# A change to a kernel

A Trainium2 kernel in raw Bass. Each change is traced through the code before it is run; then its result is given, and at the end why.

## The inputs

From the reference program:

~~~python
D_MODEL = 1024
BATCH = 1
SEQ = 256
DEPTH = 2
DEC_BATCH = 8
DEC_SEQ = 4
PAST_LEN = 256
PAGE_SIZE = 128
HEAD_DIM = 64
N_HEADS_A = D_MODEL // HEAD_DIM
MOBA_BLOCK = 256
MOBA_TOPK = 3
MOBA_QCHUNK = 128
DIL_GROUPS = ((128, 1), (512, 4), (2048, 16))
N_GROUPS_B = len(DIL_GROUPS)
N_HEADS_B = D_MODEL // (2 * HEAD_DIM)
W_MAX = max(w for w, _ in DIL_GROUPS)
ROT_DIM = HEAD_DIM // 4
ROPE_THETA = 500000.0
ATTN_SCALE = HEAD_DIM ** -0.5
D_FF = 2816
N_EXPERTS = 8
TOP_K = 2
D_FF_EXPERT = 3584
MOE_BLOCK = 128
N_A_LAYERS = DEPTH // 2
N_B_LAYERS = DEPTH - N_A_LAYERS
N_DENSE = (DEPTH + 1) // 2
N_MOE = DEPTH // 2
RMS_EPS = 1e-6
kernel_name = 'yoco_moba_dilated_moe_step'
~~~

The reference program's inputs, by name, type and shape:

~~~text
x_prompt: float32 [1, 256, 1024]
x_sample: float32 [8, 4, 1024]
cache_a_k: float32 [1, 20, 128, 16, 64]
cache_a_v: float32 [1, 20, 128, 16, 64]
cache_b_k: float32 [8, 256, 8, 64]
cache_b_v: float32 [8, 256, 8, 64]
page_table: int32 [8, 2]
norm_attn_a: float32 [1, 1024]
w_qkv_a: float32 [1, 1024, 3072]
qnorm_a: float32 [1, 64]
knorm_a: float32 [1, 64]
w_o_a: float32 [1, 1024, 1024]
norm_kv_b: float32 [1024]
w_kv_b: float32 [1024, 1024]
knorm_b: float32 [64]
norm_attn_b: float32 [1, 1024]
w_q_b: float32 [1, 1024, 1536]
qnorm_b: float32 [1, 64]
w_o_b: float32 [1, 512, 1024]
norm_ffn: float32 [2, 1024]
w_gu_dense: float32 [1, 1024, 5632]
w_down_dense: float32 [1, 2816, 1024]
w_router: float32 [1, 1024, 8]
w_gu_moe: float32 [1, 8, 1024, 7168]
w_down_moe: float32 [1, 8, 3584, 1024]
~~~

## The kernel

This version passes the check below. Parts that the changes do not touch are left out, as marked.

~~~python
import concourse.bass as bass
from concourse import mybir
from contextlib import ExitStack
F32 = mybir.dt.float32
F32R = mybir.dt.float32r
I32 = mybir.dt.int32
ALU = mybir.AluOpType
ACT = mybir.ActivationFunctionType
AXX = mybir.AxisListType.X
AXXY = mybir.AxisListType.XY
P = 128
D = 1024
# ... lines 13 to 48 left out
for _name, _n in (("ident", P), ("headsum", 32), ("headspread", P), ("featsum", P), ("cos", T), ("sin", T), ("before", P),
# ... lines 50 to 63 left out
def unit_jobs(units):
    jobs, of = [], []
    for kind, i in units:
        of.append(list(range(len(jobs), len(jobs) + (2 if kind == P_ else 1))))
        jobs += [(kind, 2 * i), (kind, 2 * i + 1)] if kind == P_ else [(kind, i)]
    return jobs, of
def build_program(nc, io):
    ctx = ExitStack()
    with ctx:
# ... lines 73 to 75 left out
        def sem(name):
            if name not in named:
                named[name] = ctx.enter_context(nc.semaphore(name))
            return named[name]
# ... lines 80 to 94 left out
        def con(name, rows=P):
            a, b = CONST[name]
            return cst[0:rows, a:b]
# ... lines 98 to 112 left out
        def attention(tag, nh, ng, nmask, off):
            b = dict(tag=tag, nh=nh, ng=ng, nj=nh // 2, nq=ng * nh // 2, w=nh * DH)
            b["units"], b["ps"] = off["units"], off["ps"]
            b["jobs"], b["of"] = unit_jobs(off["units"])
# ... lines 117 to 134 left out
            b["qblk"] = at(f"qblk_{tag}", off["qblk"], [P, ng * 4 * b["qrow"] + 32])
            b["p"] = at(f"p_{tag}", off["p"], [P, b["ps"], ng, 384])
# ... lines 137 to 159 left out
        A["score_banks"], A["pt_banks"], A["pv_banks"], A["s_bank"] = (0, 1, 7, 5), (2,), (3, 4), 6
        B["score_banks"], B["pt_banks"], B["pv_banks"], B["s_bank"] = (0, 1, 2, 5, 7), (3,), (4,), 6
        V_BANKS = (4, 6)
        def score_unit(b, k, g):
            t = next(i for i, js in enumerate(b["of"]) if k in js)
            first, n = b["of"][t][0], len(b["of"][t])
            return b["ng"] * first + n * g + k - first
        def score_bank(b, k, g):
            return b["score_banks"][score_unit(b, k, g) % len(b["score_banks"])]
        def masked_place(b, unit):
            return next(b["ng"] * k + g + 1 for k in range(len(b["jobs"])) for g in range(b["ng"]) if score_unit(b, k, g) == unit)
        def pt_bank(b, k):
            return ps[b["pt_banks"][k % len(b["pt_banks"])]]
        def pv_out(b, j):
            return ps[b["pv_banks"][j % len(b["pv_banks"])]][:, 0:SEQ]
# ... lines 175 to 178 left out
        def job_at(b, k):
            return b["jobs"][k] if 0 <= k < len(b["jobs"]) else ("", 0)
        def exped_count(b, k):
            return sum(2 if kind == P_ else 1 for kind, _ in b["jobs"][:k + 1])
        def scored_count(b, k):
            return b["ng"] * (k + 1)
        def sample_scored(b, z):
            return scored_count(b, b["jobs"].index((S_, z)))
# ... lines 187 to 227 left out
        psum = ctx.enter_context(nc.psum_tensor("psum", [P, 8, 512], F32))
        ps = [psum[:, i, :] for i in range(8)]
# ... lines 230 to 306 left out
        def key_load(eng, b, n, pages=None):
# ... lines 308 to 328 left out
        def query_block(eng, copy, b, gr):
            tg, nj, ng, groups = b["tag"], b["nj"], b["ng"], b["nj"] // 4
# ... lines 331 to 335 left out
            for g in range(ng):
# ... lines 337 to 434 left out
        def _(eng):
# ... lines 436 to 442 left out
            def cosine(b, r):
                eng.wait_ge(sem(f"gained_{b['tag']}"), r + 1)
                nc.gpsimd.tensor_tensor(b["dest"][r], b["gained"][r % 4], con("cos"), ALU.mult).then_inc(sem(f"waved_{b['tag']}"), 1)
            def sine(b, r):
                eng.wait_ge(sem(f"shuffled_{b['tag']}"), r + 1)
                nc.gpsimd.tensor_tensor(sq[:, 5 + r % 3], sq[:, 5 + r % 3], con("sin"), ALU.mult).then_inc(sem(f"waved_{b['tag']}"), 1)
# ... lines 449 to 459 left out
            def store_values(b, out):
                eng.wait_ge(sem(f"vtok_done_{b['tag']}"), b["nj"])
# ... lines 462 to 508 left out
            for i in range(NBLK + 1):
                eng.dma_start(whole(h_rows, i), zeros[:, :, :].rearrange("p r d -> p (r d)")).then_inc(sem("cleared"), 16)
            for i in range(NE, NBLK):
                eng.dma_start(whole(o_rows, i), zeros[:, :, :].rearrange("p r d -> p (r d)")).then_inc(sem("cleared"), 16)
            norm_add("norm_b", KD - 1)
            eng.wait_ge(sem("added_dn"), KD)
            eng.wait_ge(sem("out_stored"), 16)
            eng.wait_ge(sem("cleared"), 16 * (NBLK + 1 + OVER))
            eng.dma_start(B["mask"][:, :], io["mask_b"]).then_inc(sem("mask_loaded_b"), 16)
            for r in range(B["nrot"]):
                cosine(B, r)
                sine(B, r)
                if r == 12:
                    store_keys(B, io["bk"])
            eng.wait_ge(sem("gained_b"), B["nrot"])
            clear_queries(B)
            for n in (3, 4, 0, 1, 2):
                value_load(B, n)
            query_block(eng, nc.gpsimd.tensor_copy, B, 0)
            eng.wait_ge(sem("qblk_b"), 2)
            eng.wait_ge(pieces_split, B["pieces"] + (B["nrot"] + B["nv"]) // 2 + 2)
            new_keys(eng, nc.gpsimd.tensor_copy, B, 0)
            eng.wait_ge(sem("new_keys_b"), 1)
            eng.wait_ge(sem("normed_b"), B["nv"])
            eng.wait_ge(sem("spread_b"), B["nrot"])
            clear_probabilities(B)
            eng.wait_ge(sem("sblk_cleared"), 2)
            eng.wait_ge(pieces_used, PRE - SPL + 1)
            for n in (5, 6):
                value_load(B, n)
            def add_groups(k):
                kind, u = B["jobs"][k]
                p, w, tg = B["p"][:, k % B["ps"]], 384 if kind == P_ else T, "groups_added_b" if kind == P_ else "sample_groups_added_b"
                eng.wait_ge(sem("exped_b"), exped_count(B, k))
                for g in range(1, GB):
                    if g >= 2:
                        eng.wait_ge(sem("group_step"), (GB - 2) * k + g - 1)
                    ins = nc.gpsimd.tensor_tensor(p[:, 0, 0:w], p[:, 0, 0:w], p[:, g, 0:w], ALU.add)
                    ins.then_inc(sem("group_step" if g < GB - 1 else tg), 1)
            z1 = B["jobs"].index((S_, 1))
            z0 = B["jobs"].index((S_, 0))
            for k in range(len(B["jobs"])):
                if k == z0:
                    new_keys(eng, nc.gpsimd.tensor_copy, B, 1)
                    eng.wait_ge(sem("new_keys_b"), 2)
                    query_block(eng, nc.gpsimd.tensor_copy, B, 1)
                    eng.wait_ge(sem("qblk_b"), 3)
                add_groups(k)
                if k == z1 + 1:
                    for n in range(B["vring"], 2 * B["nj"]):
                        value_load(B, n)
            store_values(B, io["bv"])
            for k in range(1, KD):
                if k == 1:
                    eng.wait_ge(sem("norm_squared"), ROW_SQ + 1)
                else:
                    eng.wait_ge(sem("norm_added"), ROW_ADD + k - 1)
                eng.wait_ge(sem("norm_squared"), ROW_SQ + k + 1)
                nc.gpsimd.tensor_tensor(sq[:, 0], sq[:, 0], sq[:, k], ALU.add).then_inc(sem("norm_added"), 1)
            eng.wait_ge(sem("rows_ready"), 6)
            eng.wait_ge(sem("route_ready"), 2)
            for c in range(3):
                w = TB[c][1]
                for i in range(2):
                    nc.gpsimd.indirect_dma_start(h_flat, bass.IndirectOffsetOnAxis(ap=rowi[0:w, i, c:c + 1], axis=0),
                                                 htok[0:w, c, :], None).then_inc(sem("rows_moved"), 16)
            eng.wait_ge(sem("rows_moved"), 96)
            eng.wait_ge(sem("last_stored"), 16)
            for i in range(2):
                for c, (t0, w) in enumerate(TB):
                    nc.gpsimd.indirect_dma_start(mixed[i][0:w, c, :], None, o_flat,
                                                 bass.IndirectOffsetOnAxis(ap=rowi[0:w, 2 + i, c:c + 1], axis=0)).then_inc(sem("rows_moved"), 16)
            for b in "ab":
                eng.wait_ge(sem(f"k_stored_{b}"), 32)
                eng.wait_ge(sem(f"v_stored_{b}"), 32)
        @block.tensor
        def _(eng):
            eng.wait_ge(sem("warm_ready"), 1)
            for i in range(WARM):
                nc.tensor.matmul(ps[1 if i else 6][:, :], warm[:, 0:P], warm[:, :], start=True, stop=True)
# ... lines 589 to 594 stand in the diff
                else:
                    eng.wait_ge(sem("norm_squared"), k - POOL_SQ + 1)
                ins = nc.tensor.matmul(ps[7][:, 0:T], con("featsum"), sq[:, k], start=k == 0, stop=k == KD - 1)
                if k == KD - 1:
                    ins.then_inc(sem("norm_summed"), 1)
            def norm_total(tag, added):
                eng.wait_ge(sem("norm_added"), added)
                nc.tensor.matmul(ps[NORM_BANK[tag]][:, 0:T], con("featsum"), sq[:, 0], start=True, stop=True).then_inc(sem("norm_summed"), 1)
            def first_tile():
                eng.wait_ge(hi_ready, 1)
                for k in range(KD):
                    eng.wait_ge(sem("norm_lo_ready"), norm_count("norm_a", k))
                    nc.tensor.matmul(ps[0][:, 0:T], whi[:, 0, 2 * k * P:2 * k * P + P], hh[:, k], start=k == 0, stop=False)
                    nc.tensor.matmul(ps[0][:, 0:T], whi[:, 0, 2 * k * P:2 * k * P + P], hl[:, k], start=False, stop=False)
                take(0)
                for k in range(KD):
                    ins = nc.tensor.matmul(ps[0][:, 0:T], wlo[:, 0, 2 * k * P:2 * k * P + P], hh[:, k], start=False, stop=k == KD - 1)
                ins.then_inc(tile_sem(tiles_a, 0), 1)
                eng.wait_ge(sem("const_loaded"), 32)
            def project(b, tiles, sources):
                nrot, nt = b["nrot"], b["nrot"] + b["nv"]
                fresh = set()
                for m in range(nt + 2):
                    if m == 0 and b is A:
                        first_tile()
                        fresh.add("norm_a")
                    elif m < nt:
                        if m % 2 == 0:
                            take(b["pieces"] + m // 2)
                        if m >= 4:
                            if m - 4 < nrot:
                                eng.wait_ge(sem(f"gained_{b['tag']}"), m - 3)
                            else:
                                eng.wait_ge(sem(f"normed_{b['tag']}"), m - 3 - nrot)
                        elif b is B:
                            eng.wait_ge(sem("added_dn"), m + 5)
                        name, xh, xl = sources(m)
                        piece = b["pieces"] + m // 2
                        for k in range(KD):
                            if name not in fresh:
                                eng.wait_ge(sem("norm_lo_ready"), norm_count(name, k))
                            c = (k * 2 + m % 2) * P
                            ins = three(ps[m % 4][:, 0:T], whi[:, piece % SPL, c:c + P], wlo[:, piece % SPL, c:c + P],
                                        xh[:, k], xl[:, k], k == 0, k == KD - 1)
                        fresh.add(name)
                        ins.then_inc(tile_sem(tiles, m), 1)
                        if m == 1 and b is B:
                            norm_total("norm_b", 2 * KD - 2)
                    if m % 4 == 0 and 1 <= m // 4 <= nrot // 4:
                        g = m // 4 - 1
                        eng.wait_ge(sem(f"tile_squared_{b['tag']}"), m)
                        if g >= 1:
                            eng.wait_ge(sem(f"head_step_{b['tag']}"), floored_count(g - 1))
                        for c in range(4):
                            ins = nc.tensor.matmul(ps[4][32 * c:32 * c + 32, 0:T], con("headsum"), sq[:, (4 * g + c) % 5], start=True, stop=True)
                        ins.then_inc(sem(f"head_summed_{b['tag']}"), 1)
                    if m % 2 == 1 and 0 <= m - 7 < nrot:
                        r = m - 7
                        eng.wait_ge(sem(f"head_step_{b['tag']}"), factor_count(r // 4))
                        if r >= 2:
                            eng.wait_ge(sem(f"finished_{b['tag']}"), r)
                        for i, bank in enumerate((ps[5], ps[7])):
                            c = 32 * ((r + i) % 4)
                            nc.tensor.matmul(bank[:, 0:T], cst[c:c + 32, slice(*CONST["headspread"])], b["rs"][c:c + 32, 1], start=True, stop=True)\
                                .then_inc(sem(f"spread_{b['tag']}"), 1)
                    if nrot + 2 <= m < nt:
                        turn_values(b, m - nrot - 2)
            def turn_values(b, v):
                tg = b["tag"]
                eng.wait_ge(sem(f"normed_{tg}"), v + 1)
                if v < 2:
                    eng.wait_ge(sem(f"head_step_{tg}"), floored_count(3))
                else:
                    eng.wait_ge(sem(f"vtok_done_{tg}"), v - 1)
                for t0, n in TB:
                    ins = nc.tensor.transpose(ps[V_BANKS[v % 2]][0:n, t0:t0 + P], b["vT"][:, v, t0:t0 + n], con("ident"))
                ins.then_inc(sem(f"vtok_turned_{tg}"), 1)
            def attend(b):
                tg, nj, ng = b["tag"], b["nj"], b["ng"]
                nt = b["nrot"] + b["nv"]
                out_bank = ps[b["s_bank"]]
                def bank_free(k, g):
                    u, ring = score_unit(b, k, g), len(b["score_banks"])
                    if u < ring:
                        bank = b["score_banks"][u]
# ... lines 680 to 683 left out
                    elif ng == 1:
                        eng.wait_ge(sem(f"exped_{tg}"), exped_count(b, u - ring))
                    else:
                        eng.wait_ge(sem(f"masked_{tg}"), masked_place(b, u - ring))
                def pair_scores(ks, j):
                    eng.wait_ge(sem(f"finished_{tg}"), b["nrot"] - nj + j + 1)
                    for g in range(ng):
# ... lines 691 to 699 left out
                def sample_scores(k, z):
                    eng.wait_ge(sem(f"keys_loaded{z}"), b["group_landed"])
                    eng.wait_ge(sem(f"new_keys_{tg}"), z + 1)
                    eng.wait_ge(sem(f"qblk_{tg}"), z // (nj // 4) + 2)
                    for g in range(ng):
                        bank_free(k, g)
                        for s in range(4):
                            for c in range(4):
                                at_ = (4 * g + s) * b["qrow"] + 32 * (4 * z % nj + c)
                                ins = nc.tensor.matmul(ps[score_bank(b, k, g)][32 * c:32 * c + 32, 0:T].rearrange("p (b n) -> p b n", n=32), b["qblk"][:, at_:at_ + 32],
                                                       b["keys"][(4 * z + s) % b["kring"]][:, :, c, :], start=s == 0, stop=s == 3)
                        ins.then_inc(sem(f"scored_{tg}"), 1)
                def turn_probs(k, kind):
                    if ng == 1:
                        eng.wait_ge(sem(f"probs_{tg}"), k + 1)
                    else:
                        kinds = [x for x, _ in b["jobs"][:k + 1]]
                        if kind == S_:
                            eng.wait_ge(sem(f"sample_groups_added_{tg}"), kinds.count(kind))
                        eng.wait_ge(sem(f"sample_probs_{tg}" if kind == S_ else f"probs_{tg}"), kinds.count(kind))
                    if k == 0:
                        eng.wait_ge(sem(f"normed_{tg}"), b["nv"])
                        eng.wait_ge(sem(f"vtok_done_{tg}"), nj)
                    ring = len(b["pt_banks"])
                    if k >= ring:
                        eng.wait_ge(sem(f"pt_copied_{tg}"), k - ring + 1)
                    bank, p = pt_bank(b, k), b["p"][:, k % b["ps"], 0]
                    for c in range(2):
                        nc.tensor.transpose(bank[:, c * P:(c + 1) * P], p[:, c * P:(c + 1) * P], con("ident"))
                    w = P if kind == P_ else NSAMP
                    nc.tensor.transpose(bank[0:w, 2 * P:3 * P], p[:, 2 * P:2 * P + w], con("ident")).then_inc(sem(f"pt_turned_{tg}"), 1)
                def pair_values(ks, j):
                    eng.wait_ge(sem(f"pt_copied_{tg}"), ks[1] + 1)
                    if j == 0:
                        eng.wait_ge(sem(f"normed_{tg}"), b["nv"])
                        eng.wait_ge(sem(f"vtok_done_{tg}"), nj)
                    if j >= len(b["pv_banks"]):
                        eng.wait_ge(sem(f"o_copied_{tg}"), j - len(b["pv_banks"]) + 1)
                        eng.wait_ge(sem(f"o_low_{tg}"), j - len(b["pv_banks"]) + 1)
                    for c, t0, n in ((0, 0, 2 * P), (1, P, P)):
                        for i in range(2):
                            h = 2 * j + i
                            ins = nc.tensor.matmul(pv_out(b, j)[64 * i:64 * i + 64, t0:t0 + n], b["vtok"][:, c, h * DH:(h + 1) * DH],
                                                   b["pt"][:, h % 4, 2 * P * c:2 * P * c + n], start=c == 0, stop=c == 1)
                            if c == 1:
                                ins.then_inc(sem(f"pv_done_{tg}"), 1)
                def sample_values(k, z):
                    j0 = 4 * z % nj
                    eng.wait_ge(sem(f"pt_copied_{tg}"), k + 1)
                    if z >= 1:
                        eng.wait_ge(sem(f"so_copied_{tg}"), z)
                    eng.wait_ge(sem(f"vraw_loaded{z}"), b["group_landed"])
                    for c in range(4):
                        nc.tensor.matmul(out_bank[32 * c:32 * c + 32, 0:P], b["spn"][0:NSAMP, 32 * c:32 * c + 32],
                                         b["vtok"][0:NSAMP, 2, (j0 + c) * P:(j0 + c + 1) * P], start=True, stop=False)
                    for s in range(4):
                        n = 4 * z + s
                        slot = n % b["vring"]
                        for half in range(2):
                            for c in range(4):
                                at_ = 2 * P * s + P * half + 32 * c
                                ins = nc.tensor.matmul(out_bank[32 * c:32 * c + 32, 0:P], b["sblk"][:, at_:at_ + 32],
                                                       b["vraw"][slot][:, half, c * P:(c + 1) * P], start=False, stop=s == 3 and half == 1)
                        ins.then_inc(sem(f"spv_done_{tg}"), 1)
                pick = con("ident").rearrange("p (j s h q) -> p h s j q", j=4, s=4, h=2)
                def pick_rows(z):
                    eng.wait_ge(sem("so_scaled"), b["z0"] + z + 1)
                    for r in range(2):
                        ins = nc.tensor.matmul(out_bank[64 * r:64 * r + 64, 0:64].rearrange("p (s j q) -> p s j q", s=4, j=4),
                                               b["pvs"][:, 64 * r:64 * r + 64], pick[:, r], start=True, stop=True)
                    ins.then_inc(sem("picked"), 1)
                n, lag = len(b["units"]), 1 if ng == 1 else 2
                turn_values(b, nj - 2)
                if ng > 1:
                    turn_values(b, nj - 1)
                for t in range(n + lag + 2):
                    kind, i = unit_at(b, t)
                    if kind == P_:
                        pair_scores(jobs_of(b, t), i)
                    elif kind == S_:
                        sample_scores(jobs_of(b, t)[0], i)
                    if t == 0 and ng == 1:
                        turn_values(b, nj - 1)
# ... lines 783 to 788 stand in the diff
                    if kind2 == P_:
                        pair_values(jobs_of(b, t - lag - 1), i2)
                    elif kind2 == S_:
                        sample_values(jobs_of(b, t - lag - 1)[0], i2)
# ... lines 793 to 798 stand in the diff
                if part == 0:
                    eng.wait_ge(sem("router_scaled"), 1)
                eng.wait_ge(sem("added_wob"), 4 * part + 4)
                for c in range(4):
                    ins = nc.tensor.matmul(ps[6][32 * c:32 * c + 32, 0:T], rwg[:, 4 * part + c], xT[:, 4 * part + c], start=part == 0, stop=part == 1)
                if part == 1:
                    ins.then_inc(sem("routed"), 1)
            def residual(p0, tiles, tag, b, early=False):
                kn, xh, xl, tg = b["nj"], b["ohi"], b["olo"], b["tag"]
                per, groups = tiles[1], kn // 4
                first = 4 * (groups - 1)
                for m in range(2) if early else range(KD):
                    if early:
                        eng.wait_ge(sem(f"exped_{tg}"), exped_count(b, max(k for k in range(len(b["jobs"])) if score_bank(b, k, 0) == m)))
                    if m % per == 0:
                        take(p0 + m // per)
                    if m >= 4:
                        eng.wait_ge(sem(f"added_{tag}"), m - 3)
                    s = (p0 + m // per) % SPL
                    for k in range(first) if early else range(first if m < 2 else 0, kn):
                        if m == 0:
                            eng.wait_ge(sem(f"o_low_{tg}"), k + 1)
                            eng.wait_ge(sem(f"so_copied_{tg}"), groups + k // 4 + 1)
                        c = (k * per + m % per) * P
                        ins = three(ps[m % 4][:, 0:T], whi[:, s, c:c + P], wlo[:, s, c:c + P], xh[:, k], xl[:, k],
                                    k == 0, k == kn - 1)
                    if not early:
                        ins.then_inc(tile_sem(tiles, m), 1)
                    if tag == "wob" and m == 5:
                        router(0)
            for k in range(KD):
                norm_sum("norm_a", k)
            project(A, tiles_a, lambda m: ("norm_a", hh, hl))
            attend(A)
            residual(P_WO, tiles_wo, "wo", A)
            take(P_GU)
            take(P_GU + 1)
            for k in range(KD):
                eng.wait_ge(sem("norm_lo_ready"), norm_count("norm_f", k))
                for t in range(4):
                    slot, c = (P_GU + t // 2) % SPL, (k * 2 + t % 2) * P
                    ins = three(ps[4 + t][:, 0:T], whi[:, slot, c:c + P], wlo[:, slot, c:c + P], hh[:, k], hl[:, k], k == 0, k == KD - 1)
                    if k == KD - 1:
                        ins.then_inc(tile_sem(tiles_gu, t), 1)
            norm_total("norm_f", KD - 1)
            for i in range(1, GU_P // 2):
                for part in range(2):
                    pc = P_GU + 2 * i + part
                    take(pc)
                    if i >= 2 and part == 0:
                        eng.wait_ge(sem("gated"), 2 * (i - 1))
                    if i == 1 and part == 1:
                        eng.wait_ge(sem("norm_root"), NORMS["norm_f"] + 1)
                    for s in range(2):
                        bank = ps[4 * ((i + 1) % 2) + 2 * part + s]
                        for k in range(KD):
                            c = (k * 2 + s) * P
                            ins = three(bank[:, 0:T], whi[:, pc % SPL, c:c + P], wlo[:, pc % SPL, c:c + P], hh[:, k], hl[:, k],
                                        k == 0, k == KD - 1)
                        ins.then_inc(tile_sem(tiles_gu, 4 * i + 2 * part + s), 1)
            for m in range(KD):
                for part in range(2):
                    pc = P_DN + 2 * m + part
                    take(pc)
                    if m < 4 and part == 0:
                        if m == 0:
                            eng.wait_ge(sem("gated"), KF - 2)
                    elif part == 0:
                        eng.wait_ge(sem("added_dn"), m - 3)
                    for k in range(11):
                        kk = 11 * part + k
                        if m == 0:
                            eng.wait_ge(sem("act_lo"), kk + 1)
                        ins = three(ps[m % 4][:, 0:T], whi[:, pc % SPL, k * P:(k + 1) * P], wlo[:, pc % SPL, k * P:(k + 1) * P],
                                    gh[:, kk], gl[:, kk], kk == 0, kk == KF - 1)
                    ins.then_inc(pieces_used, 1)
            project(B, tiles_b, lambda m: ("norm_b2", hh2, hl2) if 4 <= m < 16 else ("norm_b", hh, hl))
            attend(B)
            residual(P_WOB, tiles_wob, "wob", B)
            def turn_rows(src, bank, i):
                half, c = i % 2, i // 2
                t0, w = TB[c]
                for u in range(4):
                    ins = nc.tensor.transpose(ps[bank][0:w, u * P:(u + 1) * P], src[:, 4 * half + u, t0:t0 + w], con("ident"))
                return ins
            def turn_gained(i):
                if i == 0:
                    eng.wait_ge(sem("x_gained"), KD)
                turn_rows(hn, HN_BANK[i], i).then_inc(sem("gained_turned"), 1)
            def turn_raw(i):
                eng.wait_ge(sem("rows_ready"), (2, 3, 4, 5, 6, 6)[i])
                if i == 5:
                    eng.wait_ge(sem("route_ready"), 1)
                turn_rows(xT, X_BANK[i], i).then_inc(sem("x_turned"), 1)
            router(1)
            turn_gained(0)
            turn_gained(1)
            eng.wait_ge(sem("logits_copied"), 1)
            for c, (t0, w) in enumerate(TB):
                ins = nc.tensor.matmul(ps[7][0:w, 8 * c:8 * c + 8], lg[:, t0:t0 + w], con("fold"), start=True, stop=True)
            ins.then_inc(sem("logits_turned"), 1)
            eng.wait_ge(sem("norm_added"), ROW_ADD + KD - 1)
            for c, (t0, w) in enumerate(TB):
                ins = nc.tensor.matmul(ps[5][0:w, c:c + 1], sq[:, 0, t0:t0 + w], con("ones")[:, 0:1], start=True, stop=True)
# ... lines 903 to 908 stand in the diff
                    wd = TB[d][1]
                    tri = con("before" if d == c else "ones", wd)[:, 0:w]
                    ins = nc.tensor.matmul(ps[7][0:w, 32 + 8 * c:40 + 8 * c], tri, sel[0:wd, 0, 8 * d:8 * d + 8], start=d == 0, stop=d == c)
            for d in range(3):
# ... lines 913 to 920 stand in the diff
                for c, (t0, w) in enumerate(TB):
                    if c == 2:
                        eng.wait_ge(sem("y_added"), 2)
                    for r in range(NG):
                        for j in range(4):
                            row = slice(32 * j, 32 * j + 32)
                            ins = nc.tensor.matmul(ps[j + 4 * (c % 2)][0:w, 0:256], pmt4[row, r, t0:t0 + w],
                                                   out_rows[row, r, :], start=r == 0, stop=r == NG - 1)
                    ins.then_inc(sem("scattered"), 1)
            def one_hot_turn(r):
                if r == 0:
                    eng.wait_ge(sem("one_hot"), 2)
                if r == 2:
                    eng.wait_ge(sem("pmt_copied"), 1)
                for c, (t0, w) in enumerate(TB):
                    ins = nc.tensor.transpose(ps[(6, 7, 6)[r]][:, t0:t0 + w], pm4[0:w, c, r, :], con("ident", w)[:, 0:w])
                ins.then_inc(sem("one_hot_turned"), 1)
            def gather():
                eng.wait_ge(sem("one_hot"), 1)
                for c, (t0, w) in enumerate(TB):
                    eng.wait_ge(sem("rows_ready"), 2 * c + 2)
                    for r in range(NG):
                        for j in range(4):
                            ins = nc.tensor.matmul(ps[FIRST_BANKS[r // 2]][32 * j:32 * j + 32, 256 * (r % 2):256 * (r % 2) + 256],
                                                   pm[0:w, c, 32 * r:32 * r + 32], htok[0:w, c, 256 * j:256 * j + 256],
                                                   start=c == 0 and r != 1, stop=c == 2, skip_group_check=r < 2)
                ins.then_inc(sem("rows_gathered"), 1)
            def take_expert(n, q):
                before = PRE // RAW if q % RING < RAW else 0
                eng.wait_ge(exp_loaded[q % RING], 16 * (PER // RING) * n + 16 * (before + q // RING + 1))
            def gate_or_up(n, q):
                half, part, k = q // 16, q // 8 % 2, q % 8
                wd = HALF_W[half]
                take_expert(n, q)
                for r in range(NG):
                    for j in range(4):
                        ins = nc.tensor.matmul(ps[NG * part + r][32 * j:32 * j + 32, 0:wd], xg[:, r, 32 * k:32 * k + 32],
                                               wexp[:, q % RING, wd * j:wd * j + wd], start=k == 0, stop=k == KD - 1)
                ins.then_inc(pieces_used, 1)
            def expert_begin(n):
                eng.wait_ge(sem("xg_ready"), n + 1)
                for q in range(8):
                    gate_or_up(n, q)
            def expert(n, last=False):
                for q in range(8, EXP_GU):
                    if q == 8:
                        eng.wait_ge(sem("x_rows"), 6)
                    if q == 16:
                        eng.wait_ge(sem("silu_done"), 6 * n + NG)
                    if q == 24:
                        eng.wait_ge(sem("gated_up"), 6 * n + NG)
                    gate_or_up(n, q)
                    if last and q == 8:
                        eng.wait_ge(sem("out_copied"), n + 1)
                        one_hot_turn(0)
                        one_hot_turn(1)
                    if last and q == 11:
                        one_hot_turn(2)
                kk = 0
                for dq in range(EXP_DN):
                    q = EXP_GU + dq
                    take_expert(n, q)
                    if dq == 0:
                        eng.wait_ge(sem("act_ready"), 6 * n + NG)
                        eng.wait_ge(sem("out_copied"), n + 1)
                        if last:
                            eng.wait_ge(sem("pmt_copied"), NG)
                    for k in range(DN_CHUNKS[dq]):
                        if kk == 16:
                            eng.wait_ge(sem("act_ready"), 6 * n + 2 * NG)
                        for r in range(NG):
                            for j in range(4):
                                ins = nc.tensor.matmul(ps[6 + r // 2][32 * j:32 * j + 32, 256 * (r % 2):256 * (r % 2) + 256], act[:, r, 32 * kk:32 * kk + 32],
                                                       wexp[:, q % RING, k * D + 256 * j:k * D + 256 * j + 256],
                                                       start=kk == 0 and r != 1, stop=kk == KE - 1, skip_group_check=r < 2)
                        kk += 1
                    ins.then_inc(pieces_used, 1)
            gather()
            for i in range(2, 6):
                turn_raw(i)
# ... lines 1001 to 1017 left out
        def _(eng):
# ... lines 1019 to 1025 left out
            eps = con("eps")
# ... lines 1027 to 1054 left out
            def copy_values(b, v):
# ... lines 1056 to 1061 left out
                nc.scalar.activation(b["vtok"][0:NSAMP, 2, v * P:(v + 1) * P], bank[0:NSAMP, 2 * P:3 * P], ACT.Copy)\
                    .then_inc(sem(f"vtok_done_{tg}"), 1)
            def attend(b):
                tg, nj, ng = b["tag"], b["nj"], b["ng"]
                def copy_probs(k, kind, u):
                    eng.wait_ge(sem(f"pt_turned_{tg}"), k + 1)
                    if kind == P_:
                        if u >= 4:
                            eng.wait_ge(sem(f"pv_done_{tg}"), u - 3)
                        nc.scalar.activation(b["pt"][:, u % 4, :], pt_bank(b, k)[:, 0:384], ACT.Copy).then_inc(sem(f"pt_copied_{tg}"), 1)
# ... lines 1072 to 1077 left out
                    nc.scalar.activation(b["spn"][0:NSAMP, :], pt_bank(b, k)[0:NSAMP, 2 * P:3 * P], ACT.Copy)
                    nc.scalar.activation(blk, pt_bank(b, k)[:, 0:2 * P].rearrange("p (k s x) -> p s k x", s=4, x=8), ACT.Copy)\
                        .then_inc(sem(f"pt_copied_{tg}"), 1)
                def exp(k, kind, u):
                    if k >= b["ps"] and ng == 1:
                        eng.wait_ge(sem(f"pt_turned_{tg}"), k - b["ps"] + 1)
                    p = b["p"][:, k % b["ps"]]
                    s0 = score_bank(b, k, 0)
                    src = psum[:, s0:s0 + 1, :] if ng == 1 else p
# ... lines 1087 to 1110 left out
                def output_high(j):
                    eng.wait_ge(sem(f"pv_done_{tg}"), 2 * j + 2)
                    nc.scalar.activation(b["ohi"][:, j, 0:SEQ], pv_out(b, j), ACT.Copy).then_inc(sem(f"o_copied_{tg}"), 1)
                def exp_job(k):
                    exp(k, *b["jobs"][k])
                def copy_job(k):
                    copy_probs(k, *b["jobs"][k])
# ... lines 1118 to 1125 left out
                if ng > 1:
                    copy_values(b, nj - 1)
                for t in range(len(b["units"]) + 5):
                    now = jobs_of(b, t)
                    kind4, i4 = unit_at(b, t - 4)
                    if ng == 1:
# ... lines 1132 to 1145 left out
                    else:
                        prompts = [k for k in jobs_of(b, t - 1) if b["jobs"][k][0] == P_]
                        before = jobs_of(b, t - 2)
                        for k in prompts[0:1]:
                            normalise(k, b["jobs"][k][1])
# ... lines 1151 to 1159 left out
                        for k in prompts[1:2]:
                            normalise(k, b["jobs"][k][1])
# ... lines 1162 to 1221 left out
            nc.scalar.activation(mst[0:NSAMP, 2, 1:2], ps[5][0:NSAMP, 2:3], ACT.Sqrt, bias=con("eps", NSAMP), scale=1.0 / D).then_inc(sem("column_ready"), 1)
# ... lines 1223 to 1266 left out
            nc.scalar.activation(mst[:, :, 4], mst[:, :, 3], ACT.Exp).then_inc(sem("column_ready"), 1)
# ... lines 1268 to 1284 left out
        def _(eng):
# ... lines 1286 to 1346 left out
            def attend(b):
                tg, nj, ng = b["tag"], b["nj"], b["ng"]
                groups = nj // 4
                eng.wait_ge(sem(f"mask_loaded_{tg}"), 16)
                def masked_max(k, u):
                    st = b["st"][:, u % 4]
                    if ng > 1 and k >= b["ps"]:
                        eng.wait_ge(sem(f"pt_turned_{tg}"), k - b["ps"] + 1)
                    for g in range(ng):
                        eng.wait_ge(sem(f"scored_{tg}"), score_unit(b, k, g) + 1)
                        for i, (lo, hi) in enumerate(((0, P), (P, 384))):
                            at_ = ps[score_bank(b, k, g)][:, lo:hi]
                            out = at_ if ng == 1 else b["p"][:, k % b["ps"], g, lo:hi]
                            ins = V.tensor_tensor_reduce(out=out, in0=at_, in1=b["mask"][:, 384 * g + lo:384 * g + hi], scale=1.0,
                                                         scalar=-3.0e38, op0=ALU.add, op1=ALU.max, accum_out=st[:, ng * i + g:ng * i + g + 1])
                        ins.then_inc(sem(f"masked_{tg}"), 1)
                    eng.wait_ge(sem(f"masked_{tg}"), scored_count(b, k))
                    V.tensor_reduce(st[:, 8:10], st[:, 0:2 * ng].rearrange("p (a g) -> p a g", g=ng), AXX, ALU.max, negate=True)                        .then_inc(sem(f"maxed_{tg}"), 1)
                def probabilities(k, u):
# ... lines 1366 to 1368 left out
                    if ng > 1:
# ... lines 1370 to 1375 left out
                def sample_max(k, z):
                    st, gr = b["sst"][:, z % 2], z // groups
                    if ng == 1:
                        eng.wait_ge(sem(f"scored_{tg}"), score_unit(b, k, 0) + 1)
                        bank = ps[score_bank(b, k, 0)]
                        V.tensor_tensor(bank[:, PAST:T], bank[:, PAST:T], b["mask"][:, 384 + NSAMP * gr:384 + NSAMP * (gr + 1)], ALU.add)\
                            .then_inc(sem(f"masked_{tg}"), 1)
                        eng.wait_ge(sem(f"masked_{tg}"), scored_count(b, k))
                        V.tensor_reduce(st[:, 4:5], bank[:, 0:T], AXX, ALU.max, negate=True).then_inc(sem(f"smaxed_{tg}"), 1)
                    else:
                        if k >= b["ps"]:
                            eng.wait_ge(sem(f"pt_turned_{tg}"), k - b["ps"] + 1)
                        for g in range(ng):
                            eng.wait_ge(sem(f"scored_{tg}"), score_unit(b, k, g) + 1)
                            at_ = ps[score_bank(b, k, g)][:, 0:T]
                            m0 = 384 * ng + T * (ng * gr + g)
                            V.tensor_tensor_reduce(out=b["p"][:, k % b["ps"], g, 0:T], in0=at_, in1=b["mask"][:, m0:m0 + T], scale=1.0, scalar=-3.0e38,
                                                   op0=ALU.add, op1=ALU.max, accum_out=st[:, g:g + 1]).then_inc(sem(f"masked_{tg}"), 1)
                        eng.wait_ge(sem(f"masked_{tg}"), scored_count(b, k))
                        V.tensor_reduce(st[:, 4:5], st[:, 0:ng], AXX, ALU.max, negate=True).then_inc(sem(f"smaxed_{tg}"), 1)
                def sample_probs(k, z):
                    st = b["sst"][:, z % 2]
                    eng.wait_ge(sem(f"exped_{tg}"), exped_count(b, k))
                    V.reciprocal(st[:, 8:9], st[:, 6:7]).then_inc(sem(f"sample_probs_{tg}" if ng > 1 else f"probs_{tg}"), 1)
# ... lines 1400 to 1406 left out
                def prompt_low(j):
# ... lines 1408 to 1410 left out
                    V.tensor_tensor(b["olo"][:, j, 0:SEQ], pv_out(b, j), b["ohi"][:, j, 0:SEQ].bitcast(F32), ALU.subtract)\
                        .then_inc(sem(f"o_low_{tg}"), 1)
                def max_job(k):
                    kind, u = b["jobs"][k]
                    (masked_max if kind == P_ else sample_max)(k, u)
                def probs_job(k):
                    kind, u = b["jobs"][k]
# ... lines 1418 to 1429 left out
                for t in range(len(b["units"]) + 5):
                    now, before = jobs_of(b, t), jobs_of(b, t - 1)
                    low = unit_at(b, t - (3 if ng == 1 else 4))
                    kind4, i4 = unit_at(b, t - 4)
                    if ng == 1:
# ... lines 1435 to 1536 left out
            iota = con("expert").rearrange("p (c e) -> p c e", e=NE)
# ... lines 1538 to 1547 left out
            eng.wait_ge(sem("column_ready"), 1)
# ... lines 1549 to 1560 left out
            def one_hot(e):
                for c, (t0, w) in enumerate(TB):
                    ins = V.tensor_scalar(pm[0:w, c, :], con("slots", w), pslot[0:w, c, e:e + 1], None, ALU.is_equal)
                ins.then_inc(sem("one_hot"), 1)
            def one_hot_last():
                for c, (t0, w) in enumerate(TB):
                    for r in range(NG):
                        ins = V.tensor_scalar(pm4[0:w, c, r, :].rearrange("p (j s) -> p j s", j=4),
                                              con("slots", w)[:, 32 * r:32 * r + 32].unsqueeze(1).to_broadcast([w, 4, 32]),
# ... lines 1570 to 1605 left out
            V.scalar_tensor_tensor(out=ovf[:, 3, 0:NE], in0=starts, scalar=float(CAP), in1=con("extra"), op0=ALU.mult, op1=ALU.add)
            V.tensor_tensor(s3(10), pslot[:, :, :], con("row0").rearrange("p (c e) -> p c e", e=NE), ALU.add)
# ... lines 1608 to 1629 left out
            eng.wait_ge(sem("column_ready"), 2)
# ... lines 1631 to 1684 left out
def constants():
# ... lines 1686 to 1691 left out
    put("ident", np.eye(P))
# ... lines 1693 to 1743 left out
    return tuple(np.where(m, 0.0, NEG).astype(np.float32) for m in (ma, mb))
# ... lines 1745 to 1793 left out
~~~

## The check

Each version is built for the chip and then run in the instruction-level simulator with its race detector on. The run must end, and the outputs must be finite and agree with the reference within bounds. A version can fail by a data race, a semaphore race, a deadlock, NaN or inf, wrong values, a read of memory that it has not written, or a refusal by the build. The simulator fills memory that was never written with NaN and refuses most reads of bytes that still belong to an earlier tile. The race detector takes semaphore waits and drains, with what follows from them, as order. Queue order serves between TensorE's matmuls and transposes, except in the row-tile case below; on another engine it does not order a compute instruction's write after an earlier compute instruction's read, whatever the distance. It also counts as data races, when nothing orders them, two engines on one PSUM bank and 32-partition quadrant, reads included; two matmuls from different row tiles of one tiling mode into one bank and quadrant; and two Pool instructions in which different Q7 cores both read or both write the same 16 partitions, the cores being counted from each operand's start partition. A wait on an engine's compute instruction covers its earlier compute instructions. Most reads of SBUF or PSUM bytes last written under another tensor's name are refused, padding included.

## Change 1, to the kernel above

~~~diff
--- before.py
+++ after.py
@@ -589,6 +589,9 @@
             eng.wait_ge(sem("sum_loaded"), 16)
             def take(p):
                 eng.wait_ge(pieces_split, p + 1)
+            def idle_products(out, n):
+                for i in range(n):
+                    nc.tensor.matmul(out, con("ident"), con("ident"), start=True, stop=True)
             def norm_sum(tag, k):
                 if k < POOL_SQ:
                     eng.wait_ge(sem("x_squared"), k + 1)
@@ -783,6 +786,8 @@
                     if t == n and ng == 1:
                         residual(P_WO, tiles_wo, "wo", b, True)
                     kind1, i1 = unit_at(b, t - lag)
+                    if ng > 1 and (t == 1 or t > n):
+                        idle_products(pt_bank(b, 0)[:, 384:512], 3)
                     for k in jobs_of(b, t - lag)[0:1]:
                         turn_probs(k, kind1)
                     kind2, i2 = unit_at(b, t - lag - 1)
@@ -793,6 +798,8 @@
                     kind3, i3 = unit_at(b, t - lag - 2)
                     if kind3 == S_:
                         pick_rows(i3)
+                    if ng > 1 and t > n:
+                        idle_products(pt_bank(b, 0)[:, 384:512], 3)
                     for k in jobs_of(b, t - lag)[1:2]:
                         turn_probs(k, kind1)
             def router(part):
@@ -903,6 +910,7 @@
             ins.then_inc(sem("rows_summed"), 1)
             for i in range(2, 6):
                 turn_gained(i)
+            idle_products(ps[5][:, 256:384], 1)
             eng.wait_ge(sem("chosen"), 1)
             for c, (t0, w) in enumerate(TB):
                 for d in range(c + 1):
@@ -913,8 +921,10 @@
                 wd = TB[d][1]
                 ins = nc.tensor.matmul(ps[7][:, 56:64], con("ones", wd), sel[0:wd, 0, 8 * d:8 * d + 8], start=d == 0, stop=d == 2)
             ins.then_inc(sem("placed"), 1)
+            idle_products(ps[5][:, 256:384], 3)
             turn_raw(0)
             turn_raw(1)
+            idle_products(ps[5][:, 256:384], 1)
             def scatter():
                 eng.wait_ge(sem("pmt_copied"), NG)
                 eng.wait_ge(sem("last_copied"), 2)
~~~

### Trace

1. The hunks in order.
- Hunk 1 defines `idle_products(out, n)`, which issues n TensorE matmuls ident × ident with `start=True, stop=True` and no wait or increment.
- Hunk 2 adds, for `ng > 1` (B) and `t == 1 or t > n`, three products into `pt_bank(b, 0)[:, 384:512]`, which is bank 3, before the first `turn_probs`.
- Hunk 3 adds three more there for `t > n`, after `pick_rows` and before the second `turn_probs`.
- Hunk 4 adds one product into `ps[5][:, 256:384]` after `turn_gained(2..5)` and before `chosen`.
- Hunk 5 adds three into the same place after `placed`, and one after `turn_raw(1)`.

2. Operands. `con("ident")` is [128,128] in SBUF, already an operand of transposes on this engine. The output is 128 fp32 columns of one bank over four quadrants, and 384:512 ends at the bank's 2 KiB. Both engine and memory are legal. `start=True` clears the has_written bits of the bank. Does that break a sum in bank 3? Bank 3 receives only transposes during B's attend, and they do not accumulate. This closes.

3. B's shape. `nq=ng * nh // 2` and `nj=nh // 2`; B has 8 heads, so nj = 4. The jobs are four P_ units of two jobs and S_ units z = 0, 1, giving n = 6 units and 10 jobs. Which unit is last? Pool executes `if k == z1 + 1` to load the remaining values, so some job must follow S_ 1. New keys set 1 is built at z0 and needed by z = 1, so z0 comes before z1. The last unit is therefore P_, with jobs 8 and 9. lag = 2 and t runs 0 to 9.

4. Trip t = 1. Bank 3 last held projection tiles m = 3, 7, ..., 19. Have their readers finished? `turn_values(b, nj - 1)` runs before the loop and waits `normed_b >= v + 1` = 4, the last value tile. Earlier tiles were covered by the m - 4 waits. No probabilities have been turned yet. The projection side closes on those waits.

5. Trip t = 7 (first with t > n). The first `idle_products` precedes `turn_probs(8)` and its wait `pt_copied_b >= k - ring + 1` = 8, with ring = 1. Preceding values calls waited only for the copies of units up to 3. Nothing printed certainly waits for the copy of unit 4, because t = 6 turned it and then did only `pair_values`/`sample_values` of unit 3 and, if that is an S_ unit, `pick_rows` of unit 2. A pick might bring an indirect order through `so_scaled`, whose increment stands in lines left out, so a firmer case is needed.

6. Trip t = 7 to t = 8. At the end of t = 7, `for k in jobs_of(b, t - lag)[1:2]` turns job 9: three transposes into bank 3, the last with `pt_turned_b` reaching 10. At t = 8 `unit_at(b, 8)` gives no scores, the early `residual` needs `ng == 1`, and the next TensorE instructions are the three idle products into bank 3. There is no wait between them.

7. The other side. ScalarE's `copy_probs(9)` does `eng.wait_ge(sem(f"pt_turned_{tg}"), k + 1)` and then reads `pt_bank(b, k)[:, 0:384]` over 128 partitions of bank 3. It starts once the transpose completes. Does TensorE wait for `pt_copied_b` = 10 before writing? That wait belongs to `pair_values` of unit 5, which comes after the idle products at t = 8. Read and write are unordered. Do disjoint columns (0:384 against 384:512) help? The Trainium skill's PSUM page says that two engines collide by bank × quadrant, disjoint columns included, so they do not.

8. The tail. The `rows_summed` matmuls write `ps[5][0:w, c:c+1]`, and ScalarE's Sqrt reads `ps[5][0:NSAMP, 2:3]`. Hunk 4's product writes bank 5 before `eng.wait_ge(sem("chosen"), 1)`, and `turn_gained(2..5)` contains no wait. The lines just before the Sqrt are left out, but it needs the sum, and nothing printed orders that read before the product. This is a second likely conflict. Hunk 5's products come after `chosen`; their remaining readers are in lines left out.

9. Weighing. No semaphore count changes, so no deadlock or semaphore race arises, and the idle columns hold finite numbers that no printed line reads. Step 7's conflict needs no unusual schedule: the wait is absent whatever the timing, and a race detector that counts bank and quadrant should report it, or the similar pair at t = 7. The forecast is a data race on PSUM bank 3 in B's attention tail.

Verdict before the run: it fails with a data race (chance of passing: 4 in 100).

### Result

The version failed with a data race.

~~~text
PsumBankConflict: PSUM bank conflict (core 0): Activation READ(psum) and the earlier PE WRITE(psum) both use PSUM bank 3, partitions 0-31, and nothing orders them: the earlier instruction is PE instruction #3542 and engine Activation is only synchronized with PE instructions through #3539.
Prior Instruction I-6745 :  PE Matmult out=[dt.float32@psum_set+1920:[[4096, 128], [1, 128]]] in=[dt.float32@cst_set:[[1517, 128], [1, 128]], dt.float32@cst_set:[[1517, 128], [1, 128]]] start_tensor_calc=True stop_tensor_calc=True tile_size=(128, 128) tile_position=(0, 0) 
Current Instruction I-15666 : ACT Activation wait:S[pv_done_b]>=2 out=[dt.float32@pt_b_103_set+384:[[1536, 128], [1, 384]]] in=[dt.float32@psum_set+1536:[[4096, 128], [1, 384]], 0, 1, 0] func=ActivationFunctionType.Copy  update:S[pt_copied_b]++1
~~~

## Trying a fix

Step 5 reached this place and step 9 named it: the read into `pt_b+384` is u = 5, job 7 of unit 4. The wait `pv_done_b` >= 2 is its `u - 3`. ACT is ordered through PE #3539, likely that job's last transpose; #3542 is an idle product at t = 7.

~~~diff
--- before.py
+++ after.py
@@ -788,4 +788,6 @@
                     kind1, i1 = unit_at(b, t - lag)
                     if ng > 1 and (t == 1 or t > n):
+                        if t > n:
+                            eng.wait_ge(sem(f"pt_copied_{tg}"), sum(len(js) for js in b["of"][:t - lag]))
                         idle_products(pt_bank(b, 0)[:, 384:512], 3)
                     for k in jobs_of(b, t - lag)[0:1]:
@@ -800,4 +802,5 @@
                         pick_rows(i3)
                     if ng > 1 and t > n:
+                        eng.wait_ge(sem(f"pt_copied_{tg}"), sum(len(js) for js in b["of"][:t - lag]) + len(jobs_of(b, t - lag)[0:1]))
                         idle_products(pt_bank(b, 0)[:, 384:512], 3)
                     for k in jobs_of(b, t - lag)[1:2]:
@@ -911,4 +914,5 @@
             for i in range(2, 6):
                 turn_gained(i)
+            eng.wait_ge(sem("column_ready"), 1)
             idle_products(ps[5][:, 256:384], 1)
             eng.wait_ge(sem("chosen"), 1)
~~~

The first wait asks for 8 copies at t = 7 and 10 later; the second asks for 9, then 10. Each count is one that the following turn or `pair_values` needs anyway, so no deadlock arises in the attention. `column_ready` >= 1 puts the Sqrt of bank 5 before hunk 4's product. The risk lies in left-out lines: ScalarE work ahead of that Sqrt could need a later TensorE instruction, or `X_BANK` could give bank 5 to `turn_raw(0)` or `turn_raw(1)`. Chance of passing: 77 in 100.

The patched version passed the check.

The run confirms that the version passes with the three waits; it was not run on a chip. The attention waits order ScalarE's copies before the products, which cures the conflict at the price of the overlap: the fillers no longer run while a copy is outstanding. `column_ready` mends the printed Sqrt read of bank 5, but no run tested it alone. The two risks named in the forecast, both guesses at left-out lines, did not appear.

## Why change 1 failed

The deciding rule is bank × quadrant, whatever the columns. It is stated by the check and by the Trainium skill's PSUM page. Before the change, the next TensorE write to bank 3 after a transpose group stood behind the `pt_copied_b` wait in `turn_probs` or, after job 9, in `pair_values`, so ScalarE's read was always ordered first. Bank 5 falls under the same rule: nothing printed orders the Sqrt's read before hunk 4's product, though no run showed that conflict.

A chip would be exposed as well: the same page measured TensorE write against ScalarE read as an error with wrong read data when the two overlap. Whether they overlap here is not run.

The trace in hindsight. The forecast of a data race on bank 3 was right. Steps 6 and 7 rested it on job 9 at t = 8, an equally unordered pair; the message's u = 5 fits job 7 at t = 7, which step 5 raised and left open and step 9 named as similar.

Step 5 is false in "t = 6 turned it and then did only": job 7 is turned at the end of t = 6, so no `so_scaled` wait there can cover its copy. Its "a firmer case is needed" is therefore false too.

The unit order in step 3 rests partly on the left-out `off["units"]`; u = 5 agrees with it. Step 8's bank 5 conflict with the Sqrt is likely but was never reported by a run.

To carry over. When filler matmuls are put into spare columns of a PSUM bank, check that every earlier read or write of that bank and quadrant by another engine, in any column, is ordered before the fillers, and every later one after them. A wait in the next real user of the bank comes too late if the filler stands before it.
